# A change to a kernel

A Trainium2 kernel in raw Bass. Each change is traced through the code before it is run; then its result is given, and at the end why.

## The inputs

From the reference program:

~~~python
D_MODEL = 1024
BATCH = 1
SEQ = 256
DEPTH = 2
N_META = 16
D_MIX = D_MODEL
POOL_WIDTH = D_MIX // 4
POOL_WINDOWS = (2, 4, 8, 16)
POOL_GROUP = POOL_WIDTH // len(POOL_WINDOWS)
CONV_WIDTH = D_MIX // 4
CONV_K = 3
GLA_WIDTH = D_MIX // 2
GLA_HEADS = 4
GLA_DV = GLA_WIDTH // GLA_HEADS
GLA_DK = GLA_DV // 2
GLA_KW = GLA_HEADS * GLA_DK
GLA_GATE_RANK = 16
GLA_TAU = 16.0
GLA_CHUNK = 64
D_FF = 2816
FFN_RESID = 0.5
EPS = 1e-6
PROJ_SIZES = (POOL_WIDTH, CONV_WIDTH, CONV_WIDTH, CONV_WIDTH, GLA_KW, GLA_KW, GLA_WIDTH, GLA_GATE_RANK, GLA_WIDTH)
D_PROJ = sum(PROJ_SIZES)
kernel_name = 'hymba_pool_conv_gla_macaron_block'
_drawn_inputs = setup_inputs
def setup_inputs(seed: int = 0) -> dict:
    key = jax.random.key(seed)
    ks = jax.random.split(key, 22)
    f32 = jnp.float32
    nrm = lambda k, shape, s: jax.random.normal(k, shape, f32) * s
    gain = lambda k, shape: 1.0 + 0.02 * jax.random.normal(k, shape, f32)
    return {
        'x': nrm(ks[0], (BATCH, SEQ, D_MODEL), 1.0),
        'meta': nrm(ks[1], (N_META, D_MODEL), 1.0),
        'ffn1_pre': gain(ks[2], (DEPTH, D_MODEL)),
        'ffn1_post': gain(ks[3], (DEPTH, D_MODEL)),
        'ffn1_wg': nrm(ks[4], (DEPTH, D_MODEL, D_FF), D_MODEL ** -0.5),
        'ffn1_wu': nrm(ks[5], (DEPTH, D_MODEL, D_FF), D_MODEL ** -0.5),
        'ffn1_wd': nrm(ks[6], (DEPTH, D_FF, D_MODEL), D_FF ** -0.5),
        'mix_pre': gain(ks[7], (DEPTH, D_MODEL)),
        'mix_post': gain(ks[8], (DEPTH, D_MODEL)),
        'w_in': nrm(ks[9], (DEPTH, D_MODEL, D_PROJ), D_MODEL ** -0.5),
        'pool_w': nrm(ks[10], (DEPTH, len(POOL_WINDOWS), POOL_GROUP, POOL_GROUP), POOL_GROUP ** -0.5),
        'pool_scale': gain(ks[11], (DEPTH, POOL_WIDTH)),
        'conv_w': nrm(ks[12], (DEPTH, CONV_K, CONV_WIDTH), CONV_K ** -0.5),
        'gla_w2': nrm(ks[13], (DEPTH, GLA_GATE_RANK, GLA_KW), GLA_GATE_RANK ** -0.5),
        'gla_b2': nrm(ks[14], (DEPTH, GLA_KW), 0.01),
        'gla_norm': gain(ks[15], (DEPTH, GLA_WIDTH)),
        'w_out': nrm(ks[16], (DEPTH, D_MIX, D_MODEL), D_MIX ** -0.5),
        'ffn2_pre': gain(ks[17], (DEPTH, D_MODEL)),
        'ffn2_post': gain(ks[18], (DEPTH, D_MODEL)),
        'ffn2_wg': nrm(ks[19], (DEPTH, D_MODEL, D_FF), D_MODEL ** -0.5),
        'ffn2_wu': nrm(ks[20], (DEPTH, D_MODEL, D_FF), D_MODEL ** -0.5),
        'ffn2_wd': nrm(ks[21], (DEPTH, D_FF, D_MODEL), D_FF ** -0.5),
    }
def setup_inputs(seed=0):
    import zlib
    import numpy as np
    out = dict(_drawn_inputs(seed))
    spreads = {}
    factors = {'ffn1_post': 3.232,
     'mix_post': 2.691,
     'pool_scale': 12.181,
     'gla_b2': 8.0,
     'gla_norm': 13.593,
     'ffn2_pre': 4.072,
     'ffn2_post': 16.417}
    for name, (base, spread) in spreads.items():
        noise = np.random.default_rng([zlib.crc32(name.encode()), seed]).standard_normal(out[name].shape)
        drawn = base * np.exp(spread * noise) if base else spread * noise
        out[name] = __import__('jax').numpy.asarray(drawn.astype(out[name].dtype))
    for name, factor in factors.items():
        out[name] = (out[name] * factor).astype(out[name].dtype)
    return out
~~~

## The kernel

This version passes the check below. Parts that the changes do not touch are left out, as marked.

~~~python
from contextlib import ExitStack
import numpy as np
import concourse.bass as bass
from concourse import mybir
ALU = mybir.AluOpType
ACT = mybir.ActivationFunctionType
F32 = mybir.dt.float32
F32R = mybir.dt.float32r
I32 = mybir.dt.int32
U32 = mybir.dt.uint32
P = 128
NMETA = 16
D = 1024
KT = D // P
# ... lines 15 to 19 left out
RING = 4
UNIT = 2048
DOWN_K = (6, 6, 5, 5)
LAST_K = (4, 4, 4, 4, 4, 2)
# ... lines 24 to 27 left out
ORDER = (0, 1, 4, 5, 6, 7, 2, 3)
# ... lines 29 to 45 left out
        at = P + (g // 2) * T
        c[(g % 2) * 64:(g % 2) * 64 + 64, at:at + T] = 1.0 / np.minimum(t + 1, w)
    s, t = np.arange(P)[:, None] % 32, np.arange(32)[None, :]
    at = P + 2 * T
# ... lines 50 to 54 left out
def trunk(nc, x, meta, ffn1_pre, ffn1_post, ffn1_wg, ffn1_wu, ffn1_wd, mix_pre, mix_post, w_in,
# ... lines 56 to 58 left out
    T = SEQ + NMETA
    DEPTH = w_in.shape[0]
    TAIL = T - 2 * P
    FFN_UNITS = 2 * GROUPS + 4 * len(DOWN_K)
    phases = []
    u0 = 0
# ... lines 65 to 75 left out
    def weights(ph):
        wg, wu, wd = (ffn1_wg, ffn1_wu, ffn1_wd) if ph["kind"] == "ffn1" else (ffn2_wg, ffn2_wu, ffn2_wd)
        tiled = lambda w: w[ph["layer"]].rearrange("(k p) n -> p k n", p=P)
        return tiled(wg), tiled(wu), tiled(wd)
    ctx = ExitStack()
    with ctx:
        def sb(name, shape, dt=F32):
            return ctx.enter_context(nc.sbuf_tensor(name, shape, dt))
        def sem(name):
            return ctx.enter_context(nc.semaphore(name))
        h = sb("h", [P, KT, T])
        x_hi = sb("x_hi", [P, KT, T], F32R)
        x_lo = sb("x_lo", [P, KT, T], F32R)
# ... lines 89 to 92 left out
        raw = sb("raw", [P, RING, UNIT])
        w_hi = sb("w_hi", [P, RING, UNIT], F32R)
        w_lo = sb("w_lo", [P, RING, UNIT], F32R)
# ... lines 96 to 101 left out
        eps = sb("eps", [P, 1])
# ... lines 103 to 105 left out
        ident = cst[:, 0:P]
        inv_count = cst[:, P:P + 2 * T].rearrange("p (a t) -> p a t", a=2)
        r_mem = nc.dram_tensor("r_mem", [2 * DEPTH, 4, T // 4], F32, kind="Internal").ap()
# ... lines 109 to 111 left out
        mean4 = sb("mean4", [P, T // 4])
        root4 = sb("root4", [P, T // 4])
# ... lines 114 to 139 left out
        x_tok = place("x_tok", [P, 2, D])
        meta_tok = place("meta_tok", [NMETA, D])
# ... lines 142 to 175 left out
        ps = ctx.enter_context(nc.psum_tensor("ps", [P, 8, 512], F32))
        raw_in = [sem(f"raw_in{i}") for i in range(RING)]
        unit_hi = sem("unit_hi")
        unit_lo = sem("unit_lo")
        unit_used = sem("unit_used")
        ident_in = sem("ident_in")
        gain_in = sem("gain_in")
        par_in = sem("par_in")
# ... lines 184 to 196 stand in the diff
        staged = [sem(f"staged{i}") for i in range(4)]
        par_ready = sem("par_ready")
        h_ready = sem("h_ready")
        xh_ready = sem("xh_ready")
        xl_ready = sem("xl_ready")
        sq_ready = sem("sq_ready")
        ss_pre = sem("ss_pre")
        pre_root = sem("pre_root")
        pre_inv = sem("pre_inv")
        pre_bc = sem("pre_bc")
        r_stored = sem("r_stored")
# ... lines 208 to 213 left out
        post_scaled = sem("post_scaled")
        r_post_out = sem("r_post_out")
# ... lines 216 to 219 left out
        old_mm = sem("old_mm")
# ... lines 221 to 287 left out
        for name, _, per in rows:
# ... lines 289 to 295 left out
        def load_rows(eng, name, src, per, landed):
            r0 = C[name][0]
            if name == "conv_w":
                by_tile = src.rearrange("l j (a p) -> (l j a) p", p=P)
            else:
                by_tile = src.rearrange("l (a p) -> (l a) p", p=P)
            eng.dma_start(par_rows[r0:r0 + DEPTH * per, :], by_tile).then_inc(landed, 16)
        def f32(ap):
            return ap.bitcast(F32)
        def quarters(x_, t0):
            return x_[:, t0:T].rearrange("p (j t) -> p j t", j=4)
        def squares(blk, pair):
            if phases[blk]["kind"] == "mix":
                return sq_odd if pair % 2 else dec[:, pair // 2]
            return sq_all[:, 2 * pair:2 * pair + 2]
        def spread(ph_t0, n):
# ... lines 312 to 317 stand in the diff
            return x_lo if ph["kind"] == "mix" else up_lo
        def spread_post(ph_t0):
            return ps[:, 2:6, 0:(T - ph_t0) // 4]
        POST = {"ffn1": "ffn1_post", "mix": "mix_post", "ffn2": "ffn2_post"}
        PRE = {"ffn1": "ffn1_pre", "mix": "mix_pre", "ffn2": "ffn2_pre"}
# ... lines 323 to 334 left out
        @block.sync
        def _(sp):
            def load(slot, value, *copies):
                sp.wait_ge(unit_lo, value)
# ... lines 339 to 354 stand in the diff
            def constant_loads():
                sp.dma_start(cst[:, P:], consts[:, P:]).then_inc(masks_in, 16)
                for j in range(4):
                    sp.dma_start(w2[32 * j:32 * j + NMETA, :, :], gla_w2.rearrange("l r n -> r l n")).then_inc(mix_in, 16)
                for l in range(DEPTH):
                    sp.dma_start(w_glow[:, l * KT:(l + 1) * KT, :],
                                 w_in[l].rearrange("(k p) n -> p k n", p=P)[:, :, C_GLOW:C_GLOW + NMETA])\
                      .then_inc(glow_in, 16)
                sp.wait_ge(zeroed, 1)
                for g in range(2):
                    sp.dma_start(wp[g * 64:g * 64 + 64, :, :, g * 64:g * 64 + 64].rearrange("c l a d -> c (l a) d"),
                                 pool_w.rearrange("l (a g) c d -> g c (l a) d", g=2)[g]).then_inc(mix_in, 16)
            for ph in phases:
                u0, layer = ph["u0"], ph["layer"]
                if ph["kind"] != "mix":
                    wg, wu, wd = weights(ph)
                    def up_unit(j, value, cols):
                        slot = (u0 + j) % RING
                        dst = raw[:, slot].rearrange("p (s k n) -> p s k n", s=2, k=4)
                        ks = slice(4 * (j % 2), 4 * (j % 2) + 4)
# ... lines 375 to 386 left out
                    if ph["b"] == NB - 1:
                        for half in range(2):
                            k0, cols = 0, slice(half * 512, half * 512 + 512)
                            for j, nk in enumerate(LAST_K):
                                u = u0 + UP_UNITS + len(LAST_K) * half + j
                                dst = raw[:, u % RING, 0:nk * 512].rearrange("p (k n) -> p k n", k=nk)
# ... lines 393 to 396 left out
                            if half == 0:
                                sp.wait_ge(unit_used, u0 + UP_UNITS + RING)
# ... lines 399 to 401 left out
                    with sp.Fori(0, KT // 2) as i:
                        k0 = 0
                        for j, nk in enumerate(DOWN_K):
                            slot = (u0 + UP_UNITS + j) % RING
                            dst = raw[:, slot, 0:nk * 256].rearrange("p (k n) -> p k n", k=nk)
                            cols = bass.ds(i * 256, 256)
# ... lines 408 to 410 left out
                else:
                    wi = w_in[layer].rearrange("(k p) n -> p k n", p=P)
                    wo = w_out[layer].rearrange("(k p) n -> p k n", p=P)
                    def block_unit(j, w, k0, nk, c0, n):
                        slot = (u0 + j) % RING
                        dst = raw[:, slot, 0:nk * n].rearrange("p (k n) -> p k n", k=nk)
                        half = nk // 2
# ... lines 418 to 421 left out
                    for j, (_, c0) in enumerate(PROJ):
# ... lines 423 to 425 left out
            for n, (tt, half) in enumerate(((0, 0), (0, 1), (1, 0), (1, 1))):
                cols = slice(half * 512, half * 512 + 512)
                sp.wait_ge(staged[n], 1)
                sp.dma_start(out[0, tt * P:(tt + 1) * P, cols], out_tok[:, tt, cols]).then_inc(done_out, 16)
            sp.wait_ge(done_out, 64)
        @block.scalar
        def _(act):
            dummies = iter(range(tables.shape[1]))
            def load_table(function):
                n = next(dummies)
# ... lines 436 to 443 stand in the diff
            def high(slot, n, arrived, free):
                act.wait_ge(raw_in[slot], arrived)
                act.wait_ge(unit_used, free)
                act.activation(w_hi[:, slot, 0:n], raw[:, slot, 0:n], ACT.Copy).then_inc(unit_hi, 1)
            def high_unit(u, n):
                high(u % RING, n, 32 * (u // RING + 1), u + 1)
            def split_h(bnd, gain, layer, t0):
# ... lines 451 to 457 stand in the diff
                        act.wait_ge(out_mm, bnd)
                    act.activation(x_hi[:, kk, t0:T], h[:, kk, t0:T], ACT.Copy,
                                   scale=col(gain, layer, kk)).then_inc(xh_ready, 1)
                    act.activation(f[:, kk, t0:T], h[:, kk, t0:T], ACT.Square).then_inc(sq_ready, 1)
                act.activation(r_post_sb[:, t0:T], r_post[:, t0:T], ACT.Copy).then_inc(r_post_in_sb, 1)
            def pair_evac(blk, pair, bank, t0, sem_, count):
                src = ps[:, bank:bank + 2, 0:T - t0]
                mix = phases[blk]["kind"] == "mix"
                if pair < 3:
                    act.wait_ge(sem_, count)
                    dst = squares(blk, pair)
                    act.activation(dst[:, :, t0:T], src, ACT.Square).then_inc(sq_pair, 1)
                    act.activation(f[:, 2 * pair:2 * pair + 2, t0:T], src, ACT.Copy).then_inc(pair_out, 1)
                else:
                    if mix:
                        act.wait_ge(sq_used, phases[blk]["m"] + 1)
                    dst = squares(blk, 3)
                    act.wait_ge(tile_done, blk + 1)
                    act.activation(dst[:, 0, t0:T], src[:, 0], ACT.Square).then_inc(sq_pair, 1)
                    act.wait_ge(sem_, count)
                    act.activation(dst[:, 1, t0:T], src[:, 1], ACT.Square).then_inc(sq_pair, 1)
            def high_ahead(ph, t0):
                nx = phases[ph["b"] + 1]
                act.wait_ge(gains_ready, 1)
                for n, kk in enumerate(AHEAD):
                    act.activation(x_hi[:, n, t0:T], h[:, kk, t0:T], ACT.Copy,
                                   scale=col(PRE[nx["kind"]], nx["layer"], kk)).then_inc(old_hi, 1)
                act.wait_ge(pair_out, 4 * ph["b"] + 2)
                for n, kk in enumerate(AHEAD):
                    act.activation(x_hi[:, 2 + n, t0:T], f[:, kk, t0:T], ACT.Copy,
                                   scale=both(ph["b"], n)).then_inc(old_hi, 1)
# ... lines 489 to 534 stand in the diff
                    fi = ph["f"]
                    def group(parity, ua, i4, i32, idx, dst, first=False):
                        high(ua % RING, UNIT, i32 + 32 * (ua // RING + 1), i4 + (ua + 1))
                        if first:
                            load_table(ACT.Silu)
# ... lines 540 to 542 left out
                        high((ua + 1) % RING, UNIT, i32 + 32 * ((ua + 1) // RING + 1), i4 + (ua + 2))
                        act.wait_ge(hid_mul, idx)
                        act.activation(dst, up[:, parity, :, t0:T], ACT.Copy).then_inc(hid_hi_ready, 1)
                    group(0, u0 + RING, 0, 0, GROUPS * fi + 1, hid_hi[:, 0:2, t0:T], first=True)
                    with act.Fori(0, GROUPS // 2) as i:
                        for g in (1, 2):
                            group(g % 2, u0 + 2 * g + RING, i * 4, i * 32, i * 2 + (GROUPS * fi + g + 1),
                                  hid_hi[:, bass.ds(i * 4 + 2 * g, 2), t0:T])
                    d0 = u0 + UP_UNITS
                    if bnd == NB - 1:
# ... lines 553 to 555 left out
                        for tt in range(2):
                            act.wait_ge(tok_ms, tt + 1)
# ... lines 558 to 573 left out
                else:
# ... lines 575 to 577 left out
                    def decays(j):
                        act.wait_ge(dec_arg, JOBS * m + j + 1)
                        n = T if j < TAILED or j == JOBS - 1 else 2 * P
                        if j == 0:
                            act.activation(inv_dec[:, :, :], dec[:, 0], ACT.Exp, scale=-1.0 / TAU).then_inc(inv_exp, 1)
# ... lines 583 to 585 left out
                    def scores_out(j):
                        act.wait_ge(job_mm, JOBS * m + j + 1)
                        bank = job_bank(j)
                        if j < JOBS - 2:
                            bs = 2 * BASE << (j - 1)
                            hf = bs // 2
                            for o in range(0, P, bs):
                                src = ps[o:o + hf, bank:bank + 2, 0:4 * hf].rearrange("p r (g t) -> p r g t", g=4)
                                dst = s_all[o:o + hf, :, :, o + hf:o + bs].rearrange("p c (a r) t -> p r (c a) t", r=2)
# ... lines 595 to 702 left out
        def _(v_):
# ... lines 704 to 712 left out
            def low_unit(u, n):
                low(u % RING, n, u + 1)
            def tok(r, a, t0):
                return r[:, t0:T].unsqueeze(1).to_broadcast([P, a, T - t0])
            def new_h(bnd, post, pre, layer, layer_pre, t0):
                def low_x(n):
                    kk = ORDER[n]
                    v_.wait_ge(xh_ready, 8 * bnd + n + 1)
                    v_.scalar_tensor_tensor(x_lo[:, kk, t0:T], h[:, kk, t0:T], col(pre, layer_pre, kk),
                                            f32(x_hi[:, kk, t0:T]), ALU.mult, ALU.subtract).then_inc(xl_ready, 1)
# ... lines 723 to 759 left out
                if phases[bnd]["kind"] == "mix":
                    v_.wait_ge(pre_inv, bnd + 1)
                    v_.wait_ge(glow_mm, phases[bnd]["m"] + 1)
                    w4 = T // 4
                    v_.tensor_tensor(glow, ps[:, 5, 0:w4], root4[:, 0:w4], ALU.mult).then_inc(glow_out, 1)
                for n in range(6, KT):
                    low_x(n)
            def low_ahead(ph, t0):
                nx, lo = phases[ph["b"] + 1], lows(ph)
                for n, kk in enumerate(AHEAD):
                    v_.wait_ge(old_hi, 4 * ph["b"] + n + 1)
                    v_.scalar_tensor_tensor(lo[:, n, t0:T], h[:, kk, t0:T], col(PRE[nx["kind"]], nx["layer"], kk),
                                            f32(x_hi[:, n, t0:T]), ALU.mult, ALU.subtract).then_inc(old_lo, 1)
                for n, kk in enumerate(AHEAD):
                    v_.wait_ge(old_hi, 4 * ph["b"] + n + 3)
                    v_.scalar_tensor_tensor(lo[:, 2 + n, t0:T], f[:, kk, t0:T], both(ph["b"], n),
                                            f32(x_hi[:, 2 + n, t0:T]), ALU.mult, ALU.subtract).then_inc(old_lo, 1)
            def invert(root, count, done, t0):
                w4 = (T - t0) // 4
                v_.wait_ge(root, count)
                v_.reciprocal(root4[:, 0:w4], mean4[:, 0:w4]).then_inc(done, 1)
            def last_rows(u0):
# ... lines 782 to 784 left out
                def gained(tt, half):
                    cols = slice(half * 512, half * 512 + 512)
# ... lines 787 to 791 left out
                v_.wait_ge(unit_used, d0 + len(LAST_K) + RING)
# ... lines 793 to 797 left out
                for tt in range(2):
                    v_.wait_ge(tok_mm, tt + 1)
# ... lines 800 to 803 left out
                    v_.scalar_tensor_tensor(last_ms[:, tt, 0:1], moments[:, tt, 0:1], moments[:, tt, 0:1],
                                            moments[:, tt, 1:2], ALU.mult, ALU.add).then_inc(tok_ms, 1)
                    gained(tt, 1)
                    v_.wait_ge(tok_rms, tt + 1)
                    c = mark(v_.reciprocal(last_inv[:, tt, 0:1], last_rms[:, tt, 0:1]))
                    v_.wait_ge(dve, c)
                    for half in range(2):
                        cols = slice(half * 512, half * 512 + 512)
                        v_.wait_ge(ends_tr, 2 + KT + 2 * tt + half + 1)
                        v_.scalar_tensor_tensor(out_tok[:, tt, cols], out_tok[:, tt, cols], last_inv[:, tt, 0:1],
                                                ps[:, 2 * tt + half, :], ALU.mult, ALU.add)\
                          .then_inc(staged[2 * tt + half], 1)
            def other_parameters():
                v_.wait_ge(ends_tr, 1 + KT + 1)
                c = mark(v_.tensor_copy(par[:, n_first:n_rows], ps[:, 2, n_first:n_rows]))
                v_.wait_ge(dve, c)
                for name in ("ffn1_post", "ffn2_post"):
                    cs = slice(C[name][0], C[name][0] + DEPTH * KT)
                    last = v_.tensor_scalar(par[:, cs], par[:, cs], 0.5, None, ALU.mult)
                c = mark(last)
# ... lines 824 to 873 stand in the diff
                if ph["kind"] != "mix":
                    fi = ph["f"]
                    def group(parity, ua, i4, idx, first=False):
                        low(ua % RING, UNIT, i4 + (ua + 1))
                        g_src = ps[:, 4 * parity:4 * parity + 2, 0:T - t0]
                        if first and bnd:
                            v_.wait_ge(unit_used, i4 + (ua + 2))
# ... lines 881 to 884 left out
                        if first:
                            v_.wait_ge(r_pre_in, 16 * (fi + 1))
                        v_.wait_ge(unit_used, i4 + (ua + 2))
# ... lines 888 to 925 left out
                else:
# ... lines 927 to 1075 left out
                    v_.reciprocal(la[:, 1, 0:wo], la[:, 0, 0:wo]).then_inc(o_inv, 1)
# ... lines 1077 to 1105 left out
        def _(pool):
# ... lines 1107 to 1111 left out
            pool.sem_inc(hid_lo_ready, 1)
            pool.sem_inc(hid_lo_ready, 1)
            def add_squares(blk, pairs, t0):
# ... lines 1115 to 1119 left out
                    step_[0] += 1
                    pool.wait_ge(sq_step, step_[0])
                if pairs == 2:
                    pool.sem_inc(sq_used, 1)
                pool.tensor_tensor(acc[:, 0, t0:T], acc[:, 0, t0:T], acc[:, 1, t0:T], ALU.add).then_inc(sq_acc, 1)
# ... lines 1125 to 1134 stand in the diff
                    add_h_squares(bnd, t0)
                if ph["kind"] != "mix":
                    fi = ph["f"]
                    def group(parity, idx, dst_hi, dst_lo):
                        pool.wait_ge(silu_done, idx)
# ... lines 1140 to 1143 left out
                        pool.tensor_tensor(dst_lo, up[:, parity, :, t0:T], f32(dst_hi), ALU.subtract)\
                            .then_inc(hid_lo_ready, 1)
                    group(0, GROUPS * fi + 1, hid_hi[:, 0:2, t0:T], hid_lo[:, 0:2, t0:T])
                    with pool.Fori(0, GROUPS // 2) as i:
                        for g in (1, 2):
                            tiles = bass.ds(i * 4 + 2 * g, 2)
                            group(g % 2, i * 2 + (GROUPS * fi + g + 1), hid_hi[:, tiles, t0:T], hid_lo[:, tiles, t0:T])
                    if bnd < NB - 1:
# ... lines 1152 to 1158 stand in the diff
                    pool.memset(z_pad[:, :, 0:2], 0.0)
                    if ph["t_out"]:
                        pool.memset(q[:, :, 0:ph["t_out"]], 0.0)
                    pool.memset(qd[:, 1], 0.0)
                    pool.memset(kd[:, 1], 0.0)
# ... lines 1164 to 1212 left out
        def _(pe):
# ... lines 1214 to 1217 left out
            def unit(slot, count, view, k_list, m_list, bank, xs, t0, k_first, k_last, high=None, low=None,
                     m_sets=None, after=None, before_last=None, at=-1, between=None):
                pe.wait_ge(unit_lo, count)
                xh, xl = xs
                m_sets = m_sets or [m_list]
                def low_part(kk, kg, ms_):
                    pe.wait_ge(*low(kg))
                    for mm in ms_:
                        last = pe.matmul(ps[:, bank + mm, 0:T - t0], view(w_hi, kk, mm), xl[:, kg, t0:T],
                                         start=False, stop=kg == k_last)
                    return last
# ... lines 1229 to 1250 left out
                last.then_inc(unit_used, 1)
            def up_view(slot):
                def view(w, kk, mm):
                    tiles = w[:, slot].rearrange("p (s k n) -> p s k n", s=2, k=4)
                    return tiles[:, mm // 2, kk, (mm % 2) * P:(mm % 2 + 1) * P]
                return view
            def k_view(slot, nk, n):
                def view(w, kk, mm):
                    return w[:, slot, 0:nk * n].rearrange("p (k n) -> p k n", k=nk)[:, kk, mm * P:(mm + 1) * P]
                return view
            def add_tile(bank, src, t0, first, last):
                w4 = (T - t0) // 4
                for j in range(4):
                    ins = pe.matmul(ps[32 * j:32 * j + 32, bank, 0:w4], ones[:, 0:32],
                                    src[:, t0 + j * w4:t0 + (j + 1) * w4], start=first, stop=last)
                return ins
            def spread_roots(t0, done, bank=4):
                w4 = (T - t0) // 4
# ... lines 1269 to 1271 left out
                ins.then_inc(done, 1)
# ... lines 1273 to 1286 left out
            def opening(ph, view_of, t0):
                u0, bnd = ph["u0"], ph["b"]
                def first_token(mm):
                    return ph["t_out"] if ph["kind"] == "mix" and mm < 2 else t0
# ... lines 1291 to 1293 left out
                def decay_gate():
                    pe.wait_ge(r_pre_out, ph["m"] + 1)
                    pe.wait_ge(mix_in, 96)
                    w4 = T // 4
                    for a in range(2):
                        for j in range(4):
                            rows_ = slice(32 * j, 32 * j + NMETA)
# ... lines 1301 to 1319 stand in the diff
                    if ph["kind"] == "mix":
                        pe.wait_ge(glow_ready, 1)
                        w4 = T // 4
                        for kk in range(KT):
                            for j in range(4):
                                last = pe.matmul(ps[32 * j:32 * j + NMETA, 5, 0:w4], w_glow[:, ph["layer"] * KT + kk, :],
                                                 h[:, kk, j * w4:(j + 1) * w4], start=kk == 0, stop=kk == KT - 1)
                        last.then_inc(glow_mm, 1)
                def low_products():
                    for n, kg in enumerate(ORDER):
                        if n == 0:
                            sums()
                        if ph["kind"] == "mix" and n == 2:
                            pe.wait_ge(out_scaled, bnd)
                            spread_pre()
                        if ph["kind"] == "mix" and n == 5:
                            decay_gate()
                        view = view_of((u0 + kg // 4) % RING)
                        pe.wait_ge(xl_ready, 8 * bnd + n + 1)
                        for mm in range(2 if kg in AHEAD else 0, 4):
                            ta = first_token(mm)
                            last = pe.matmul(ps[:, mm, ta - t0:T - t0], view(w_hi, kg % 4, mm), x_lo[:, kg, ta:T],
# ... lines 1342 to 1377 stand in the diff
                        ta = first_token(mm)
# ... lines 1379 to 1392 stand in the diff
                at = ta - nx["t_in"]
                n, kk, lo = 2 * src + tile, AHEAD[tile], lows(ph)
                for mm in m_list:
                    last = mm3(ps[:, bank + mm, at:at + T - ta], view(w_hi, kk, mm), view(w_lo, kk, mm), x_hi[:, n, ta:T],
                               lo[:, n, ta:T], tile == 0, src == 1 and tile == 1)
                return last
            def last_down(d0, hid_tile, ups):
                def products(half, j, tt):
                    u = d0 + len(LAST_K) * half + j
                    nk, k0 = LAST_K[j], sum(LAST_K[:j])
                    o = ps[:, 4 + 2 * half + tt, :]
                    rows_ = slice(NMETA + tt * P, NMETA + (tt + 1) * P)
                    w = lambda w_, kk: w_[:, u % RING, kk * 512:(kk + 1) * 512]
                    pe.wait_ge(unit_lo, u + 1 + RING)
                    for kk in range(nk):
                        kg = k0 + kk
                        if half == 0 and tt == 0:
                            pe.wait_ge(*hid_tile(kg))
                        pe.matmul(o, hid_hi[:, kg, rows_], w(w_hi, kk), start=kg == 0, stop=False)
                        pe.matmul(o, hid_lo[:, kg, rows_], w(w_hi, kk), start=False, stop=False)
                        last = pe.matmul(o, hid_hi[:, kg, rows_], w(w_lo, kk), start=False, stop=kg == FT - 1)
                    return last
                def residual(tt, half):
# ... lines 1416 to 1418 left out
                    last.then_inc(ends_tr, 1)
                n = len(LAST_K)
                for half in range(2):
                    for j in range(n if half == 0 else n - 2):
                        products(half, j, 0)
                        products(half, j, 1).then_inc(unit_used, 1)
# ... lines 1425 to 1433 left out
            def stay_warm(bank, products):
                for _ in range(products):
                    pe.matmul(ps[:, bank, 0:T], ones[:, 0:P], ones[:, :], start=True, stop=True)
            for _ in range(RING):
                pe.sem_inc(unit_used, 1)
            pe.wait_ge(ones_set, 1)
            stay_warm(0, WARM_START)
            pe.wait_ge(ident_in, 16)
            pe.wait_ge(gain_in, 16)
            pe.transpose(ps[:, 2, 0:n_first], par_rows[0:n_first, :], ident[0:n_first, 0:n_first]).then_inc(ends_tr, 1)
            pe.wait_ge(meta_in, 16)
            for kk in range(KT):
# ... lines 1446 to 1462 stand in the diff
                if ph["kind"] != "mix":
                    fi = ph["f"]
                    def group(parity, ja, i4, idx):
                        pe.wait_ge(up_evac, idx)
                        for j in range(2):
                            u = u0 + ja + j
                            unit(u % RING, i4 + (u + 1 + RING), up_view(u % RING), range(4 * j, 4 * j + 4), range(4),
                                 4 * parity, xs, t0, 0, KT - 1)
                    pe.wait_ge(up_evac, GROUPS * fi + 1)
# ... lines 1472 to 1478 stand in the diff
                    d0 = u0 + UP_UNITS
                    hid = (hid_hi, hid_lo)
                    pe.wait_ge(up_evac, GROUPS * fi + GROUPS + 1)
                    def hid_tile(kg):
                        return (hid_lo_ready, GROUPS * fi + kg // 2 + 1 + 2)
                    if bnd == NB - 1:
                        last_down(d0, hid_tile, GROUPS * fi + GROUPS + 2)
                        continue
                    for pair in range(KT // 2):
                        if pair == 2 and bnd == 0:
                            pe.wait_ge(par_in, 16 * (len(rows) - 1))
                            pe.transpose(ps[:, 2, 0:n_rows], par_rows[0:n_rows, :], ident[0:n_rows, 0:n_rows])\
                              .then_inc(ends_tr, 1)
                        if pair >= 2:
                            pe.wait_ge(pair_out, 4 * bnd + pair - 1)
                        k0 = 0
# ... lines 1495 to 1508 left out
                else:
# ... lines 1510 to 1512 left out
                    def part(name, bank, k0, k1):
                        u = u0 + 2 + names.index(name)
                        view = k_view(u % RING, 8, 256)
                        ta = proj_from(ph, name)
                        if k0 == 0:
                            pe.wait_ge(unit_lo, u + 1 + RING)
# ... lines 1519 to 1522 left out
                        if k1 == KT:
                            last.then_inc(unit_used, 1)
# ... lines 1525 to 1677 left out
~~~

## The check

Each version is built for the chip and then run in the instruction-level simulator with its race detector on. The run must end, and the outputs must be finite and agree with the reference within bounds. A version can fail by a data race, a semaphore race, a deadlock, NaN or inf, wrong values, a read of memory that it has not written, or a refusal by the build. The simulator fills memory that was never written with NaN and refuses most reads of bytes that still belong to an earlier tile. The race detector takes semaphore waits and drains, with what follows from them, as order. Queue order serves between TensorE's matmuls and transposes, except in the row-tile case below; on another engine it does not order a compute instruction's write after an earlier compute instruction's read, whatever the distance. It also counts as data races, when nothing orders them, two engines on one PSUM bank and 32-partition quadrant, reads included; two matmuls from different row tiles of one tiling mode into one bank and quadrant; and two Pool instructions in which different Q7 cores both read or both write the same 16 partitions, the cores being counted from each operand's start partition. A wait on an engine's compute instruction covers its earlier compute instructions. Most reads of SBUF or PSUM bytes last written under another tensor's name are refused, padding included.

## Change 1, to the kernel above

~~~diff
--- before.py
+++ after.py
@@ -184,13 +184,15 @@
         masks_in = sem("masks_in")
         mix_in = sem("mix_in")
         x_in = [sem(f"x_in{i}") for i in range(2)]
+        x_sq = sem("x_sq")
+        second_in = sem("second_in")
         meta_in = sem("meta_in")
         meta_tr = sem("meta_tr")
         meta_h = sem("meta_h")
-        first_up_in = sem("first_up_in")
         first_in = sem("first_in")
         first_hi = sem("first_hi")
         first_lo = sem("first_lo")
+        pool_lo = sem("pool_lo")
         zeroed = sem("zeroed")
         ones_set = sem("ones_set")
         ends_tr = sem("ends_tr")
@@ -312,6 +314,8 @@
             w = (T - ph_t0) // 4
             src = ps[:, 4:8, 0:w]
             return src if n == 1 else src.unsqueeze(1).to_broadcast([P, n, 4, w])
+        def k_part(w, u, k0, nk):
+            return w[:, u % RING].rearrange("p (s k n) -> p s k n", s=2, k=4)[:, :, k0:k0 + nk]
         r_post = ps[:, 4, P:P + T]
         r_post_sb = sq_odd[:, 0]
         def lows(ph):
@@ -339,16 +343,13 @@
                 for dst, src in copies:
                     sp.dma_start(dst, src).then_inc(raw_in[slot], 16)
             def first_unit():
-                wg, wu, _ = weights(phases[0])
                 dst = raw[:, 0].rearrange("p (s k n) -> p s k n", s=2, k=4)
                 sp.dma_start(meta_tok[:, :], meta).then_inc(meta_in, 16)
-                for half in range(2):
-                    cols, ks = slice(half * 512, half * 512 + 512), slice(2 * half, 2 * half + 2)
-                    for tt in range(2):
-                        sp.dma_start(x_tok[:, tt, cols], x[0, tt * P:(tt + 1) * P, cols]).then_inc(x_in[half], 16)
-                    if half:
-                        sp.dma_start(dst[:, 0, ks], wg[:, ks, 0:256]).then_inc(raw_in[0], 16)
-                    sp.dma_start(dst[:, 1, ks], wu[:, ks, 0:256]).then_inc(raw_in[0] if half else first_up_in, 16)
+                for tt in range(2):
+                    sp.dma_start(x_tok[:, tt, :], x[0, tt * P:(tt + 1) * P, :]).then_inc(x_in[tt], 16)
+                for ks, landed in ((slice(1, 2), second_in), (slice(2, 4), raw_in[0])):
+                    for s_, w in enumerate(weights(phases[0])[0:2]):
+                        sp.dma_start(dst[:, s_, ks], w[:, ks, 0:256]).then_inc(landed, 16)
             def other_rows():
                 for name, src, per in rows[1:]:
                     load_rows(sp, name, src, per, par_in)
@@ -436,8 +437,8 @@
                 act.activation(tables[:, n:n + 1], ones[:, 0:1], function)
             act.dma_start(cst[:, 0:P], consts[:, 0:P]).then_inc(ident_in, 16)
             load_rows(act, *rows[0], gain_in)
-            act.dma_start(raw[:, 0, 0:512].rearrange("p (k n) -> p k n", k=2), weights(phases[0])[0][:, 0:2, 0:256])\
-               .then_inc(first_in, 16)
+            for s_, w in enumerate(weights(phases[0])[0:2]):
+                act.dma_start(raw[:, 0, 1024 * s_:1024 * s_ + 256], w[:, 0, 0:256]).then_inc(first_in, 16)
             act.wait_ge(ones_set, 1)
             act.wait_ge(eps_set, 1)
             load_table(ACT.Sqrt)
@@ -451,7 +452,7 @@
                 act.wait_ge(post_scaled, bnd)
                 act.activation(quarters(r_post, t0), spread_post(t0), ACT.Copy).then_inc(r_post_out, 1)
                 for n, kk in enumerate(ORDER):
-                    act.wait_ge(h_ready, 8 * bnd + n + 1)
+                    act.wait_ge(h_ready, 8 * (bnd - 1) + n + 1)
                     if n == 0:
                         act.wait_ge(old_mm, bnd)
                     if kk == AHEAD[0]:
@@ -489,46 +490,57 @@
             def high_x(kk):
                 act.wait_ge(h_ready, kk + 1)
                 act.activation(x_hi[:, kk, :], h[:, kk, :], ACT.Copy, scale=col("ffn1_pre", 0, kk)).then_inc(xh_ready, 1)
-            def first_high():
-                tiles = lambda w: w[:, 0].rearrange("p (s n) -> p s n", s=2)[:, :, 512:1024]
-                act.wait_ge(raw_in[0], 32)
-                act.activation(tiles(w_hi), tiles(raw), ACT.Copy).then_inc(unit_hi, 1)
-            def first_part(s_, arrived):
-                act.wait_ge(arrived, 16)
-                act.activation(w_hi[:, 0, 1024 * s_:1024 * s_ + 512], raw[:, 0, 1024 * s_:1024 * s_ + 512], ACT.Copy)\
-                   .then_inc(first_hi, 1)
-            first_part(0, first_in)
-            first_part(1, first_up_in)
+            def high_part(u, k0, nk, arrived, count, done):
+                act.wait_ge(arrived, count)
+                act.activation(k_part(w_hi, u, k0, nk), k_part(raw, u, k0, nk), ACT.Copy).then_inc(done, 1)
+            def x_squares(n, rows_, src):
+                act.activation(src, src, ACT.Square, accum_out=mean4[0:rows_, n:n + 1]).then_inc(x_sq, 1)
+            high_part(0, 0, 1, first_in, 32, first_hi)
             act.wait_ge(par_ready, 1)
+            act.wait_ge(meta_h, 1)
             high_x(0)
+            high_part(0, 1, 1, second_in, 32, first_hi)
             high_x(1)
-            first_high()
+            high_part(0, 2, 2, raw_in[0], 32, unit_hi)
             high_x(2)
             high_x(3)
-            high_unit(1, UNIT)
-            for kk in range(4, KT):
-                high_x(kk)
-            for kk in range(KT):
-                act.activation(f[:, kk, :], h[:, kk, :], ACT.Square).then_inc(sq_ready, 1)
+            high_part(1, 0, 2, raw_in[1], 32, first_hi)
+            high_x(4)
+            high_x(5)
+            high_part(1, 2, 2, raw_in[1], 32, unit_hi)
+            high_x(6)
+            high_x(7)
             high_unit(2, UNIT)
+            for tt in range(2):
+                x_squares(tt, P, x_tok[:, tt, :])
+            x_squares(2, NMETA, meta_tok[:, :])
             for ph in phases:
                 u0, layer, bnd, t0 = ph["u0"], ph["layer"], ph["b"], ph["t_in"]
                 if bnd:
                     split_h(bnd, {"ffn1": "ffn1_pre", "mix": "mix_pre", "ffn2": "ffn2_pre"}[ph["kind"]], layer, t0)
                 w4 = (T - t0) // 4
-                act.wait_ge(ss_pre, bnd + 1)
-                act.activation(mean4[:, 0:w4], ps[:, 4, 0:w4], ACT.Sqrt, bias=eps[:, :],
-                               scale=1.0 / D).then_inc(pre_root, 1)
+                if bnd:
+                    act.wait_ge(ss_pre, bnd)
+                    act.activation(mean4[:, 0:w4], ps[:, 4, 0:w4], ACT.Sqrt, bias=eps[:, :],
+                                   scale=1.0 / D).then_inc(pre_root, 1)
+                else:
+                    act.wait_ge(x_sq, 3)
+                    act.activation(mean4[:, 0:3], mean4[:, 0:3], ACT.Sqrt, bias=eps[:, :], scale=1.0 / D).then_inc(pre_root, 1)
+                    act.wait_ge(pre_inv, 1)
+                    whole = r_mem[0].rearrange("j t -> (j t)")
+                    for n, (to, rows_) in enumerate(((NMETA, P), (NMETA + P, P), (0, NMETA))):
+                        act.dma_start(whole[to:to + rows_].rearrange("(p a) -> p a", a=1), root4[0:rows_, n:n + 1])                           .then_inc(r_stored, 16)
                 if ph["kind"] == "mix":
                     high_unit(u0 + 3, UNIT)
                     act.wait_ge(pre_bc, ph["m"] + 1)
                     act.activation(quarters(r_pre, t0), spread(t0, 1), ACT.Copy).then_inc(r_pre_out, 1)
                 else:
                     fi = ph["f"]
-                    act.wait_ge(pre_inv, bnd + 1)
-                    act.dma_start(r_mem[fi, :, 0:w4], root4[0:P:32, 0:w4]).then_inc(r_stored, 16)
+                    if bnd:
+                        act.wait_ge(pre_inv, bnd + 1)
+                        act.dma_start(r_mem[fi, :, 0:w4], root4[0:P:32, 0:w4]).then_inc(r_stored, 16)
                     high_unit(u0 + 3, UNIT)
-                    act.wait_ge(r_stored, 16 * (fi + 1))
+                    act.wait_ge(r_stored, 16 * (fi + 3))
                     act.dma_start(quarters(r_pre, t0), r_mem[fi:fi + 1, :, 0:w4].to_broadcast([P, 4, w4]))\
                        .then_inc(r_pre_in, 16)
                 if ph["kind"] != "mix":
@@ -824,50 +836,53 @@
                 v_.wait_ge(dve, c)
                 v_.sem_inc(par_ready, 1)
             v_.memset(ones[:, :], 1.0).then_inc(ones_set, 1)
+            v_.memset(mean4[:, 0:4], 1.0)
             v_.memset(eps[:, :], EPS).then_inc(eps_set, 1)
             for _ in range(RING):
                 v_.sem_inc(unit_lo, 1)
             v_.sem_inc(up_evac, 1)
             v_.sem_inc(up_evac, 1)
-            def first_low():
-                tiles = lambda w: w[:, 0].rearrange("p (s n) -> p s n", s=2)[:, :, 512:1024]
-                v_.wait_ge(unit_hi, 1)
-                v_.tensor_tensor(tiles(w_lo), tiles(raw), f32(tiles(w_hi)), ALU.subtract).then_inc(unit_lo, 1)
-            def first_part(s_):
-                part_ = slice(1024 * s_, 1024 * s_ + 512)
-                v_.wait_ge(first_hi, s_ + 1)
-                v_.tensor_tensor(w_lo[:, 0, part_], raw[:, 0, part_], f32(w_hi[:, 0, part_]), ALU.subtract)\
-                  .then_inc(first_lo, 1)
+            def low_part(u, k0, nk, highs, count, done):
+                v_.wait_ge(highs, count)
+                v_.tensor_tensor(k_part(w_lo, u, k0, nk), k_part(raw, u, k0, nk), f32(k_part(w_hi, u, k0, nk)),
+                                 ALU.subtract).then_inc(done, 1)
             v_.wait_ge(ends_tr, 1)
             v_.tensor_copy(par[:, 0:n_first], ps[:, 2, 0:n_first]).then_inc(par_ready, 1)
             v_.wait_ge(meta_tr, 1)
             v_.tensor_copy(h[:, :, 0:NMETA], ps[:, 3, 0:KT * NMETA].rearrange("p (k t) -> p k t", k=KT)).then_inc(meta_h, 1)
+            def first_h(kk, n):
+                v_.wait_ge(ends_tr, 2 + 2 * (kk // 2 + 1) - 1)
+                src = ps[:, 4 + kk // 2, 2 * P * (kk % 2):2 * P * (kk % 2 + n)].rearrange("p (k t) -> p k t", k=n)
+                v_.tensor_copy(h[:, kk:kk + n, NMETA:T], src).then_inc(h_ready, n)
             def low_x(kk):
+                v_.wait_ge(meta_h, 1)
                 v_.wait_ge(xh_ready, kk + 1)
                 v_.scalar_tensor_tensor(x_lo[:, kk, :], h[:, kk, :], col("ffn1_pre", 0, kk),
                                         f32(x_hi[:, kk, :]), ALU.mult, ALU.subtract).then_inc(xl_ready, 1)
-            def first_h(kk):
-                v_.wait_ge(ends_tr, kk + 2)
-                v_.tensor_copy(h[:, kk, NMETA:T], ps[:, 4 + kk % 4, 0:2 * P]).then_inc(h_ready, 1)
-            first_h(0)
-            first_h(1)
-            first_part(0)
-            first_part(1)
-            first_h(2)
-            first_h(3)
-            first_low()
-            for kk in range(4):
-                low_x(kk)
-            for kk in range(4, KT):
-                first_h(kk)
-            low_unit(1, UNIT)
+            low_part(0, 0, 1, first_hi, 1, first_lo)
+            first_h(0, 1)
+            first_h(1, 1)
+            first_h(2, 2)
+            low_x(0)
+            low_part(0, 1, 1, first_hi, 2, first_lo)
+            low_x(1)
+            first_h(4, 2)
+            low_part(0, 2, 2, unit_hi, 1, unit_lo)
+            low_x(2)
+            low_x(3)
+            first_h(6, 2)
+            low_part(1, 0, 2, first_hi, 3, first_lo)
             for kk in range(4, KT):
                 low_x(kk)
-            v_.wait_ge(unit_hi, 3)
-            v_.tensor_tensor(w_lo[:, 2, 0:UNIT // 2], raw[:, 2, 0:UNIT // 2], f32(w_hi[:, 2, 0:UNIT // 2]), ALU.subtract)
-            invert(pre_root, 1, pre_inv, 0)
-            v_.tensor_tensor(w_lo[:, 2, UNIT // 2:UNIT], raw[:, 2, UNIT // 2:UNIT], f32(w_hi[:, 2, UNIT // 2:UNIT]),
-                             ALU.subtract).then_inc(unit_lo, 1)
+            v_.wait_ge(first_lo, 3)
+            v_.wait_ge(pool_lo, 1)
+            v_.sem_inc(unit_lo, 1)
+            low_part(2, 0, 2, unit_hi, 3, first_lo)
+            v_.wait_ge(first_lo, 4)
+            v_.wait_ge(pool_lo, 2)
+            v_.sem_inc(unit_lo, 1)
+            v_.wait_ge(pre_root, 1)
+            v_.reciprocal(root4[:, 0:3], mean4[:, 0:3]).then_inc(pre_inv, 1)
             for ph in phases:
                 u0, layer, bnd, t0 = ph["u0"], ph["layer"], ph["b"], ph["t_in"]
                 low_unit(u0 + 3, UNIT)
@@ -1125,10 +1140,14 @@
             step_ = [0]
             def add_h_squares(bnd, t0):
                 for n in (0, 2, 4):
-                    pool.wait_ge(sq_ready, 8 * bnd + n + 2)
-                    pool.wait_ge(h_ready, 8 * bnd + n + 4)
+                    pool.wait_ge(sq_ready, 8 * (bnd - 1) + n + 2)
+                    pool.wait_ge(h_ready, 8 * (bnd - 1) + n + 4)
                     pool.tensor_tensor(f[:, ORDER[n], t0:T], f[:, ORDER[n], t0:T], f[:, ORDER[n + 1], t0:T], ALU.add)\
                         .then_inc(sq_sum, 1)
+            for u in (1, 2):
+                pool.wait_ge(unit_hi, u + 1)
+                pool.tensor_tensor(k_part(w_lo, u, 2, 2), k_part(raw, u, 2, 2), f32(k_part(w_hi, u, 2, 2)), ALU.subtract)\
+                    .then_inc(pool_lo, 1)
             for ph in phases:
                 bnd, t0 = ph["b"], ph["t_in"]
                 if bnd:
@@ -1152,7 +1171,7 @@
                         add_squares(bnd, 3, t0)
                 else:
                     m = ph["m"]
-                    pool.wait_ge(ss_pre, bnd + 1)
+                    pool.wait_ge(ss_pre, bnd)
                     pool.memset(s_c[:, :, :, :], 0.0)
                     pool.memset(s_last[:, :, :], 0.0)
                     pool.memset(s_all.rearrange("p c h t -> p (c h) t")[:, :, 0:P], 0.0)
@@ -1301,19 +1320,10 @@
                             last = pe.matmul(ps[:, 4 + j, a * w4:(a + 1) * w4], w2[rows_, ph["layer"], a * P:(a + 1) * P],
                                              glow[rows_, :], start=True, stop=True)
                     last.then_inc(z_mm, 1)
-                def with_low(j):
-                    view = view_of((u0 + j) % RING)
-                    for kk in range(4):
-                        kg = 4 * j + kk
-                        pe.wait_ge(xl_ready, kg + 1)
-                        for mm in range(4):
-                            last = pe.matmul(ps[:, mm, 0:T], view(w_hi, kk, mm), x_lo[:, kg, :],
-                                             start=False, stop=kg == KT - 1)
-                    last.then_inc(unit_used, 1)
                 def sums():
                     pe.wait_ge(r_post_in_sb, bnd)
                     pe.wait_ge(sq_sum, 3 * bnd)
-                    pe.wait_ge(sq_ready, 8 * bnd + KT)
+                    pe.wait_ge(sq_ready, 8 * bnd)
                     for n in (0, 2, 4, 6, 7):
                         last = add_tile(4, f[:, ORDER[n]], t0, n == 0, n == KT - 1)
                     last.then_inc(ss_pre, 1)
@@ -1342,36 +1352,34 @@
                                              start=False, stop=kg == (7 if mm < 2 else AHEAD[-1]))
                     last.then_inc(unit_used, 2)
                 def first_units():
-                    def products(w, j, k_list):
-                        view = view_of(j)
-                        for kk in k_list:
-                            kg = 4 * j + kk
-                            pe.wait_ge(xh_ready, kg + 1)
-                            for mm in range(4):
-                                pe.matmul(ps[:, mm, 0:T], view(w, kk, mm), x_hi[:, kg, :],
-                                          start=kg == 0 and w is w_hi, stop=False)
+                    def products(w, xs_, kg):
+                        view = view_of(kg // 4)
+                        for mm in range(4):
+                            last = pe.matmul(ps[:, mm, 0:T], view(w, kg % 4, mm), xs_[:, kg, :],
+                                             start=kg == 0 and w is w_hi and xs_ is x_hi, stop=kg == KT - 1 and xs_ is x_lo)
+                        return last
+                    highs = ((first_hi, 1), (first_hi, 2), (unit_hi, 1), None, (first_hi, 3), None, (unit_hi, 2), None)
+                    lows_ = ((first_lo, 1), (first_lo, 2), (unit_lo, 1 + RING), None, (first_lo, 3), None, (pool_lo, 1), None)
                     pe.wait_ge(par_ready, 1)
                     pe.wait_ge(meta_h, 1)
-                    pe.wait_ge(first_hi, 2)
-                    products(w_hi, 0, (0, 1))
-                    first_tiles(4)
-                    pe.wait_ge(first_lo, 2)
-                    products(w_lo, 0, (0, 1))
-                    pe.wait_ge(unit_hi, 1)
-                    products(w_hi, 0, (2, 3))
-                    pe.wait_ge(unit_lo, 1 + RING)
-                    products(w_lo, 0, (2, 3))
-                    with_low(0)
-                    pe.wait_ge(unit_hi, 2)
-                    products(w_hi, 1, range(4))
-                    pe.wait_ge(unit_lo, 2 + RING)
-                    products(w_lo, 1, range(4))
+                    for kg in range(KT):
+                        pe.wait_ge(xh_ready, kg + 1)
+                        if highs[kg]:
+                            pe.wait_ge(*highs[kg])
+                        products(w_hi, x_hi, kg)
+                        if lows_[kg]:
+                            pe.wait_ge(*lows_[kg])
+                        products(w_lo, x_hi, kg)
+                        pe.wait_ge(xl_ready, kg + 1)
+                        last = products(w_hi, x_lo, kg)
+                        if kg % 4 == 3:
+                            last.then_inc(unit_used, 1)
                 if bnd == 0:
                     first_units()
-                if bnd:
-                    pe.wait_ge(r_post_out, bnd)
-                    pe.wait_ge(unit_lo, u0 + 2 + RING)
-                for n, kg in enumerate(ORDER if bnd else ()):
+                    return
+                pe.wait_ge(r_post_out, bnd)
+                pe.wait_ge(unit_lo, u0 + 2 + RING)
+                for n, kg in enumerate(ORDER):
                     view = view_of((u0 + kg // 4) % RING)
                     pe.wait_ge(xh_ready, 8 * bnd + n + 1)
                     for mm in range(2 if kg in AHEAD else 0, 4):
@@ -1379,14 +1387,7 @@
                         o = ps[:, mm, ta - t0:T - t0]
                         pe.matmul(o, view(w_hi, kg % 4, mm), x_hi[:, kg, ta:T], start=n == 0 and mm >= 2, stop=False)
                         pe.matmul(o, view(w_lo, kg % 4, mm), x_hi[:, kg, ta:T], start=False, stop=False)
-                if bnd:
-                    low_products()
-                    return
-                pe.wait_ge(sq_ready, KT)
-                for kk in range(KT):
-                    last = add_tile(4, f[:, kk], t0, kk == 0, kk == KT - 1)
-                last.then_inc(ss_pre, 1)
-                with_low(1)
+                low_products()
             def ahead_of(ph, nx, m_list, src, tile, bank):
                 view = up_view(nx["u0"] % RING) if nx["kind"] != "mix" else k_view(nx["u0"] % RING, 4, 512)
                 ta = nx["t_out"] if nx["kind"] == "mix" else nx["t_in"]
@@ -1446,17 +1447,13 @@
                 last = pe.transpose(ps[:, 3, kk * NMETA:(kk + 1) * NMETA], meta_tok[:, kk * P:(kk + 1) * P],
                                     ident[0:NMETA, 0:NMETA])
             last.then_inc(meta_tr, 1)
-            def first_tiles(k0):
-                pe.wait_ge(x_in[k0 // 4], 32)
-                for kk in range(k0, k0 + 4):
-                    if kk >= 4:
-                        pe.wait_ge(h_ready, kk - 3)
-                    for tt in range(2):
-                        last = pe.transpose(ps[:, 4 + kk % 4, tt * P:(tt + 1) * P],
-                                            x_tok[:, tt, kk * P:(kk + 1) * P], ident)
-                    last.then_inc(ends_tr, 1)
-            first_tiles(0)
-            stay_warm(0, 1)
+            for tt in range(2):
+                pe.wait_ge(x_in[tt], 16)
+                for kk in range(KT):
+                    at = 2 * P * (kk % 2) + tt * P
+                    last = pe.transpose(ps[:, 4 + kk // 2, at:at + P], x_tok[:, tt, kk * P:(kk + 1) * P], ident)
+                    if tt:
+                        last.then_inc(ends_tr, 1)
             for ph in phases:
                 u0, layer, bnd, t0 = ph["u0"], ph["layer"], ph["b"], ph["t_in"]
                 xs = (x_hi, x_lo)
@@ -1472,7 +1469,7 @@
                     opening(ph, up_view, t0)
                     if bnd:
                         pe.wait_ge(out_scaled, bnd)
-                    pe.wait_ge(pre_root, bnd + 1)
+                        pe.wait_ge(pre_root, bnd + 1)
                     with pe.Fori(0, GROUPS // 2) as i:
                         for g in (1, 2):
                             group(g % 2, 2 * g, i * 4, i * 2 + (GROUPS * fi + g + 1))
~~~

### Trace

1. The hunks in order.
- Semaphores `x_sq`, `second_in` and `pool_lo` are added; `first_up_in` goes.
- `k_part` is a view of four-k halves of a unit in `raw`/`w_hi`/`w_lo`.
- Sync: `x_tok` loads per `tt` into `x_in[tt]`, and unit 0 in k pieces on `second_in` and `raw_in[0]`.
- Scalar queue: k=0 of unit 0 on `first_in` (two DMAs).
- `split_h`: the `h_ready` threshold falls from `8 * bnd` to `8 * (bnd - 1)`.
- Scalar start: `high_part`, and squares of `x_tok`/`meta_tok` into `mean4[:, 0:3]`. The `f` squares and their 8 `sq_ready` increments go. Root and store for phase 0 are new, and `ss_pre`/`r_stored` thresholds move.
- Vector: memset of `mean4`, `low_part`, `first_h(kk, n)`, three-column reciprocal.
- Pool: low parts of units 1 and 2; `sq_ready`, `h_ready` and `ss_pre` thresholds fall.
- PE: `with_low` goes, `sums` threshold falls, `first_units` is per-k, transposes fill banks 4 to 7, and the `pre_root` wait now stands under `if bnd`.

2. Do the loads cover unit 0? `first_in` covers k=0 of both weights: offsets 0:256 and 1024:1280 (32). `second_in` covers k=1 (32). `raw_in[0]` covers k=2,3 (32). The Scalar waits are 32 each. `x_in[tt]` gets 16 and PE waits 16. Unit 1 on `raw_in[1]` reaches 32, as `high_unit` expects for u=1. All covered.

3. Transposes: `ends_tr` is 1 after the parameter transpose. The `tt=1` trips add 8, reaching 9. `first_h` waits `2 + 2 * (kk // 2 + 1) - 1`: 3 for kk=0 and 1, 5 for kk=2, 7 for 4, 9 for 6. Each value means that both tiles of bank `4 + kk // 2` are complete, so no Vector read shares a bank with a live PE write. Columns `2 * P * (kk % 2) + tt * P` end at 512, one bank. The later expected counts stay: 9 before the next `ends_tr` increment, as before.

4. Does the start deadlock? Scalar needs, past `ones_set` and `eps_set`, only DMAs for `first_hi` 1, then `par_ready`, `meta_h` and `h_ready` 1. Vector gives the first two, then waits `first_hi` 1 (already issued) and gives `h_ready` 1, 2, 4. Scalar then reaches `first_hi` 2, `unit_hi` 1 and `first_hi` 3 with no further Vector need. Vector's `low_x(0)` and later waits are met. `first_h(4, 2)` gives 6, `first_h(6, 2)` gives 8. `high_unit(2)` needs `unit_used` 3, and PE starts it at 4. Pool needs `unit_hi` 2 and 3; Vector then gets `pool_lo` 1 and 2. No cycle.

5. Weight counts. `first_hi`: 1 (k0), 2 (k1), 3 (unit 1, k0-1). `unit_hi`: 1 (unit 0), 2 (unit 1), 3 (unit 2). `first_lo`: 1, 2, 3, 4. PE waits `(first_hi, 3)` at kg=4, `(unit_hi, 2)` at 6, `(first_lo, 3)` at 4 and `(pool_lo, 1)` at 6: all match. Could `unit_lo` 1 + RING be met by another increment? The `sem_inc` to RING+2 follows `v_.wait_ge(first_lo, 3)`, which covers the earlier `low_part(0, 2, 2, ...)`. A reload of `raw` slot 1 waits on `unit_lo`, which is raised only after `pool_lo` 1. Closed.

6. The new squares write in place over `x_tok` and `meta_tok`. Are PE's reads over? `high_x(7)` waits `h_ready` 8, given by `first_h(6, 2)` after `ends_tr` 9; `meta_h` covers the meta transposes. Closed. What else lies at those bytes through `place` is left out.

7. `mean4[:, 0:3]` in the root: column 2 rows 16 to 127 hold the memset 1.0, and Scalar's `par_ready` wait covers that memset. The Scalar accumulator outputs are waited by `x_sq` 3. Reciprocal follows `pre_root` 1, the DMAs follow `pre_inv` 1. They write 16..143, 144..271 and 0..15 of `whole`, all 272 tokens. `r_stored` is 48 and the wait is `16 * (0 + 3)` = 48; the next ffn phase stores once, 64 = `16 * (1 + 3)`. Closed.

8. PE in phase 0 writes banks 0-3 after `par_ready` and `meta_h`, which free banks 2 and 3. Banks 4-7 are rewritten by the odd group after `xl_ready` 8, later than `first_h(6, 2)`. Two `unit_used` increments come out of `first_units`, as two units require. The `pre_root` wait is not needed there, since Scalar's root no longer reads bank 4 in phase 0. Closed.

9. Counts that drop with phase 0. `ss_pre` no longer rises in phase 0, since only `sums` raises it: in phase bnd it reaches bnd, matching `ss_pre, bnd`. `sq_ready` lost its 8 start increments; in phase bnd `split_h` brings it from 8(bnd-1) to 8·bnd. The Pool wait `8 * (bnd - 1) + n + 2` and PE's `8 * bnd` fit.

10. `h_ready` was lowered in the same way. Did its start increments go too? `first_h` still has `.then_inc(h_ready, n)`: 1 + 1 + 2 + 2 + 2 = 8, and `high_x(kk)` consumes 1 to 8. The old `first_h` also gave 8, and the old `split_h` waited `8 * bnd + n + 1`, that is 9 to 16 in phase 1. So the later block updates, whose increment lines in `new_h` are left out and unchanged, lift it from 8 to 16 there.

11. Run `split_h` at bnd = 1. `act.wait_ge(h_ready, 8 * (bnd - 1) + n + 1)` is 1 for n=0 and 8 for n=7. The semaphore has been 8 since before phase 0 closed. Every one of these waits passes at once. At bnd = 2 the waits are 9 to 16, all met by phase 1's increments. Every boundary is one full phase stale.

12. Does another wait order the read of `h[:, kk, t0:T]` after Vector's new values? Before the first copy stand `post_scaled` ≥ bnd and `old_mm` ≥ bnd; at `AHEAD[0]` stands `out_mm`. `post_scaled` precedes Scalar's own copy of `spread_post` into `r_post`: it marks the first tile of block output scaled by the inverse norm. The residual update needs that scaling, so the `h` write falls after that signal. `old_mm` and `out_mm` are PE products. None waits on the writes of `h`. Vector's `low_x` waits on `xh_ready`, the opposite direction. So Scalar's Copy into `x_hi` reads `h[:, 0]` unordered with Vector's write of it in boundary 1.

13. The second instruction of that loop, Square into `f[:, kk, t0:T]`, also overwrites block output that the residual update must read; the same missing order makes it a write against an unordered read. In Pool, `h_ready, 8 * (bnd - 1) + n + 4` is equally void: at bnd=1 it asks for 4, 6 and 8.

14. Ranking: phase 0 holds together. The first fault is at boundary 1, where Scalar's read of `h` meets Vector's update with nothing between them. It does not depend on timing, since the threshold is met long before on every schedule. Stale values would also follow, but the race detector meets the unordered pair first. It is not a semaphore race in kind: the increments come from one engine in order, and only the threshold is too low. The forecast is a data race.

Verdict before the run: it fails with a data race (chance of passing: 3 in 100).

### Result

The version failed with a data race.

~~~text
RaceCondition: Single-core race (core 0)
READ(h) without proper synchronization with prior op WRITE(h) which is DVE instruction #102, but this READ is only synchronized with DVE instructions through #101.
Prior Instruction I-1877 : DVE TensorScalarPtr wait:S[post_scaled]>=1 out=[dt.float32@h_set:[[2176, 128], [1, 272]]] in=[dt.float32@f_set:[[2176, 128], [1, 272]], dt.float32@par_set+16:[[128, 128], [1, 1]], dt.float32@h_set:[[2176, 128], [1, 272]]] op0=AluOpType.mult reverse0=False op1=AluOpType.add reverse1=False apply_transpose=False is_tensor_scalar_addr=False is_scalar_tensor_tensor=True is_tensor_tensor_scan=False negate_second_output=False  update:S[h_ready]++1
Current Instruction I-833 : ACT Activation wait:S[old_mm]>=1 out=[dt.float32r@x_hi_set:[[2176, 128], [1, 272]]] in=[dt.float32@h_set:[[2176, 128], [1, 272]], 0, dt.float32@par_set+32:[[128, 128], [1, 1]], 0] func=ActivationFunctionType.Copy  update:S[xh_ready]++1
~~~

## Trying a fix

Steps 11 and 12 found it: ACT I-833 reads `h` with `h_ready` no longer ordering it after DVE write #102 (I-1877), leaving DVE covered only through #101. `first_h` still adds 8, so both lowered thresholds, Scalar's and Pool's from step 13, must return to `8 * bnd`.

~~~diff
--- before.py
+++ after.py
@@ -453,5 +453,5 @@
                 act.activation(quarters(r_post, t0), spread_post(t0), ACT.Copy).then_inc(r_post_out, 1)
                 for n, kk in enumerate(ORDER):
-                    act.wait_ge(h_ready, 8 * (bnd - 1) + n + 1)
+                    act.wait_ge(h_ready, 8 * bnd + n + 1)
                     if n == 0:
                         act.wait_ge(old_mm, bnd)
@@ -1142,5 +1142,5 @@
                 for n in (0, 2, 4):
                     pool.wait_ge(sq_ready, 8 * (bnd - 1) + n + 2)
-                    pool.wait_ge(h_ready, 8 * (bnd - 1) + n + 4)
+                    pool.wait_ge(h_ready, 8 * bnd + n + 4)
                     pool.tensor_tensor(f[:, ORDER[n], t0:T], f[:, ORDER[n], t0:T], f[:, ORDER[n + 1], t0:T], ALU.add)\
                         .then_inc(sq_sum, 1)
~~~

At boundary 1 Scalar now waits for 9 to 16 and Pool for 12, 14 and 16, which only the block's own updates supply, so each read and overwrite follows its update. The `sq_ready` and `ss_pre` thresholds stay lowered, because their start increments really went. The remaining risk is a left-out wait that still expects those lost increments, or an overlap of placed tiles that the early race hid; neither shows in the printed lines. Chance of passing: 85 in 100.

The patched version passed the check.

The pass confirms that `h_ready` was the fault and that nothing else in the change fails the check; the patched version was not run on a chip. The patch cures the race with real order and keeps the rest of the change, lowered `sq_ready` and `ss_pre` counts included. It gives up only the early start that the low thresholds allowed. Pool's hunk was not tested alone and is not proven necessary.

## Why change 1 failed

The rule comes from the message: a read has to be ordered after the earlier write, and a wait whose count was already reached by increments before that write does not order the read after it. Before the change `8 * bnd + n + 1` gave that order. The Trainium skill's architecture page says that engines run in parallel and meet only through semaphores, so on a chip Scalar can read old or half-updated `h`, and its Square can overwrite `f` before the update reads it (not run).

The trace in hindsight. Steps 10 to 12 decided it. Step 10 relied on left-out increments in `new_h`; the message confirms one with `update:S[h_ready]++1`. Step 12 inferred that the update follows `post_scaled`, and the message prints that wait. Step 13's void Pool thresholds are gone from the patched version. Once Scalar's wait is right, Pool's wait on `sq_ready` for n + 2 already follows the updates of the two tiles it adds; whether its own `h_ready` wait is still needed was not run. Step 5 on the reload of `raw` slot 1 and step 6 on `place` rested on left-out lines; the patched version keeps those parts and meets no fault there.

To carry over. When a change removes first-phase work and shifts semaphore thresholds down by a phase, count that phase's remaining increments for each semaphore separately, and move each threshold only by as much as that semaphore's count really changed.
